# Hybrid transformer layer: gated convolution, capped softplus attention, MLP, paged cache

A Trainium2 kernel in raw Bass, and a series of changes to it. Each change is traced through the code, then its result is given.

The kernel runs one layer over 1024 prompt tokens and 64 sample tokens, with all engines in parallel and explicit semaphores between them. In the first phase PE, the scalar engine and the vector engine each loop `NPAIR` times over one shared list `order`, which interleaves eighteen dense input products (six kinds times three column chunks, in PSUM banks 0 to 2) with sixteen attention units that pass through logits, softplus, suffix sums, weights, turns and `av`. A second phase loops over the sample sequences two at a time, transposes cache pages through the `TURN` banks, and alternates `keys` and `values` on PE, the scalar engine and the vector engine. Projections, gates, the output product and the MLP follow, with fp32 operands split into a high and a low part. Counting semaphores, many with starting credits equal to the ring depth, order each buffer's writer, readers and next writer.

## The inputs

The reference program's inputs, by name, type and shape:

~~~text
x_prompt: float32 [1, 1024, 1024]
x_sample: float32 [8, 8, 1024]
cache_k: float32 [1, 80, 128, 8, 64]
cache_v: float32 [1, 80, 128, 8, 64]
state_conv: float32 [1, 8, 2, 512]
page_table: int32 [8, 8]
norm1_w: float32 [1, 1024]
w_in: float32 [1, 1024, 5120]
conv_w: float32 [1, 3, 512]
w_proj_conv: float32 [1, 512, 1024]
w_proj_attn: float32 [1, 512, 1024]
att_bias: float32 [1, 8]
w_out: float32 [1, 1024, 1024]
norm2_w: float32 [1, 1024]
w_up: float32 [1, 1024, 4096]
w_down: float32 [1, 4096, 1024]
norm_f_w: float32 [1024]
~~~

## The kernel

This version passes the check below. Parts that the changes do not touch are left out, as marked.

~~~python
from contextlib import ExitStack
import concourse.bass as bass
from concourse import mybir
F32 = mybir.dt.float32
F32R = mybir.dt.float32r
I32 = mybir.dt.int32
ALU = mybir.AluOpType
ACT = mybir.ActivationFunctionType
P = 128
EPS = 1e-6
Z_MAX = 40.0
MASKED = -1e30
Q, K, V, C, U, B = range(6)
GRAN = 4
N_CONST = 6
N_EARLY, N_STEPS = 5, 79
CONV_STEPS = 7
def ds(start, size):
    return bass.ds(start, size)
def hybrid_layer(nc, x_prompt, x_sample, cache_k, cache_v, state_conv, page_table, norm1_w, w_in, conv_w,
                 w_proj_conv, w_proj_attn, att_bias, w_out, norm2_w, w_up, w_down, norm_f_w,
                 y_prompt, y_sample, k_prompt, v_prompt, conv_prompt, k_sample, v_sample, conv_sample):
    _, SEQ, D = x_prompt.shape
    NSEQ, NEW, _ = x_sample.shape
    _, N_POOL, PAGE, NH, HD = cache_k.shape
    N_PAGES = page_table.shape[1]
    DC = state_conv.shape[3]
    D_FF = w_up.shape[2]
    SMP = NSEQ * NEW
    NTOK = SEQ + SMP
    KT = D // P
    NB = SEQ // P
    NPAIR = NH * HD // P
    PAST = N_PAGES * PAGE
    KEYS = PAST + SMP
    NQ = D_FF // D
    NITER = NSEQ // 2
    assert PAGE == P and 2 * HD == P and DC == NPAIR * P and NB == 8 and PAST == 8 * P and 2 * NEW * NSEQ == P
    CH = [(0, 364), (364, 728), (728, NTOK)]
    COL = {Q: 3 * DC, K: 3 * DC + D // 2, V: 3 * DC + D, C: DC, U: 2 * DC, B: 0}
    COL_GC, COL_GA = 3 * DC + 3 * NH * HD, 3 * DC + 3 * NH * HD + D
# ... lines 42 to 52 left out
    def rows(w):
        return w.rearrange("o (k p) n -> p (o k) n", p=P)
    win, wpc, wpa, wo, wup, wdn = map(rows, (w_in, w_proj_conv, w_proj_attn, w_out, w_up, w_down))
    ctx = ExitStack()
    with ctx:
        cursor = [(nc.sbuf_base + 31) // 32 * 32]
        def place(name, shape, dt, at=None):
            size = 4
            for n in shape[1:]:
                size *= n
            off = cursor[0] if at is None else at
            if at is None:
                cursor[0] += (size + 31) // 32 * 32
            return nc.alloc_sbuf_tensor_at(name, shape, dt, offset=off)
# ... lines 67 to 82 left out
        WIDE = KT * NTOK
# ... lines 84 to 97 left out
        CW = 364
# ... lines 99 to 101 left out
        CWB = -(-4 * CW // 32) * 32
        XIN = r4 + 4 * NTOK + CWB
# ... lines 104 to 108 left out
        NY = 3
        yst = [place(f"yst{s}", [P, D], F32, r1 + s * 4 * D) for s in range(NY)]
        sqf = place("sqf", [P, D], F32, r1 + NY * 4 * D)
        wfb = place("wfb", [P, D], F32, r2)
        cursor[0] = r2
        qs = place("qs", [P, NPAIR * SMP], F32)
        ks = place("ks", [P, NPAIR * SMP], F32)
        vs = place("vs", [SMP, NPAIR * P], F32)
        scratch = cursor[0]
        qh, ql = place("qh", [P, SEQ], F32R), place("ql", [P, SEQ], F32R)
        kh, kl = place("kh", [P, NTOK], F32R), place("kl", [P, NTOK], F32R)
        vhl = place("vhl", [P, NB * 2 * P], F32R)
        NV = 2 + SEQ + NSEQ * (2 + NEW)
        vcu = place("vcu", [P, NV], F32)
        NZ, NT = 4, 4
        zc = [place(f"zc{s}", [P, SEQ], F32) for s in range(NZ)]
        sp = [place(f"sp{s}", [P, SEQ], F32) for s in range(2)]
        th = [place(f"th{s}", [P, 512], F32R) for s in range(NT)]
        tl = [place(f"tl{s}", [P, 512], F32R) for s in range(NT)]
        stage = [place(f"stage{s}", [P, GRAN * P], F32) for s in range(2)]
        otmp = place("otmp", [P, 2 * P], F32)
        assert cursor[0] <= nc.sbuf_usable_end, cursor[0] - nc.sbuf_usable_end
        cursor[0] = scratch
        cache = [place(f"cache{s}", [P, GRAN * NPAIR * P], F32) for s in range(4)]
        ROWS = NPAIR * 2 * NEW
        NWIN = 2 * NPAIR
        WIN = P + 2 * NEW
# ... lines 136 to 146 left out
        def f32(t):
            return t.bitcast(F32)
        def blocks(t, n=P):
            return t.rearrange("p (k n) -> p k n", n=n)
        ps = ctx.enter_context(nc.psum_tensor("ps", [P, 8 * 512], F32))
        X_BANK = [2 + 2 * (b % 3) for b in range(NB + 1)]
        def bank(b, a=0, e=512):
            return ps[:, b * 512 + a:b * 512 + e]
        ZB, TURN, AVB = 3, 5, 7
        credits = []
        def sem(name, credit=0):
            s = ctx.enter_context(nc.semaphore(name))
            if credit:
                credits.append((s, credit))
            return s
# ... lines 162 to 217 left out
        UNITS = 2 * NB
        UNIT = [(h, t) for top in range(NB - 1, 0, -2) for h in range(2) for t in (top, top - 1)]
        def width(u):
            return (UNIT[u][1] + 1) * P
        def groups(u):
            n = width(u) // P
            return [(a, min(a + GRAN, n)) for a in range(0, n, GRAN)]
        order = []
        dense = iter([(k, c) for k in range(6) for c in range(3)])
        def dense_step():
            order.append(("dense", *next(dense)))
        def unit_slot(n):
            def has(u):
                return 0 <= u < UNITS
            if has(n + 1):
                order.append(("logits", n + 1))
            if has(n):
                order.append(("softplus", n))
            if has(n - 1):
                order.append(("suffix", n - 1))
            if has(n - 3):
                order.extend(("low", n - 3, j) for j in range(len(groups(n - 3))))
            if has(n + 1):
                order.append(("cap", n + 1))
            if has(n - 1):
                order.append(("weights", n - 1))
            if has(n - 4):
                order.append(("out", n - 4))
            if taps:
                order.append(taps.pop(0))
            dense_half(n)
            if has(n - 2):
                order.extend(("turn", n - 2, j) for j in range(len(groups(n - 2))))
            if has(n - 3):
                order.extend(("av", n - 3, j) for j in range(len(groups(n - 3))))
        FIRST, LAST = 2, UNITS + 3
        N_LATE = 8
        late, taps = [], []
        def work(n):
            return 2 * P + sum(width(u) for u in (n + 1, n - 1, n - 2, n - 3) if 0 <= u < UNITS)
        total = sum(work(n) for n in range(FIRST, LAST + 1))
        def dense_half(n):
            seen = sum(work(m) for m in range(FIRST, n + 1))
            while n >= FIRST and len(late) < 2 * N_LATE and seen * 2 * N_LATE >= (len(late) + 1) * total * 0.84:
                half = len(late) % 2
                chunk = next(dense) if half == 0 else late[-1][1:]
                late.append((("first_half", "second_half")[half], *chunk))
                if late[-1] == ("first_half", B, 1):
                    order.extend(taps)
                    taps.clear()
                order.append(late[-1])
                if late[-1] == ("first_half", B, 0):
                    taps.extend(("conv", w) for w in range(3))
        for _ in range(7):
            dense_step()
        order.append(("k_out", 0))
        unit_slot(-1)
        dense_step()
        order += [("k_out", 1), ("k_out", 2)]
        unit_slot(0)
        dense_step()
        unit_slot(1)
        dense_step()
        order += [("v_out", j) for j in range(3)]
        for n in range(2, LAST + 1):
            unit_slot(n)
        assert next(dense, None) is None
        TURNS = [e for e in order if e[0] in ("k_out", "v_out", "turn")]
        turn_no = {e: n for n, e in enumerate(TURNS)}
        N_TURN = len(TURNS)
        W_TURNS = [e for e in order if e[0] == "turn"]
        w_no = {e: n for n, e in enumerate(W_TURNS)}
        N_W = len(W_TURNS)
        assert N_TURN % 2 == 0 and N_W % NT == 0 and UNITS % NZ == 0
        N_DENSE = 18
        P1_DENSE = NPAIR * N_DENSE
        S_TURNS = 4 * GRAN + 3 + 2
        K_TURNS = 4 * GRAN
        BY_DVE = [t < 4 or t % 2 == 1 for t in range(4 * GRAN)]
        DVE_PAGES = sum(BY_DVE)
        ACT_PAGES = 4 * GRAN - DVE_PAGES
        def kct_copied(eng, j, t):
            if BY_DVE[t]:
                eng.wait_ge(kct_dve, j * DVE_PAGES + sum(BY_DVE[:t + 1]) + 2)
            else:
                eng.wait_ge(kct_act, j * ACT_PAGES + t + 1 - sum(BY_DVE[:t + 1]) + 2)
        def key_use(j):
            return 0 if isinstance(j, int) and j == 0 else j * 2 - 1
        def value_use(j, last):
            return 2 * NITER - 1 if last else j * 2 + 2
        def newest_keys(j, last):
            return j if last else j + 1
        def out_use(j):
            return 0 if isinstance(j, int) and j == 0 else j - 1
        def turns_before(j):
            return 0 if isinstance(j, int) and j == 0 else S_TURNS - K_TURNS
        def s_weights_turned(j, last):
            return j * S_TURNS + (K_TURNS if last else 2 * K_TURNS)
        def copy_keys(eng, j, between, dve, made, copy):
            last_wait = None
            for t in range(4 * GRAN):
# ... lines 319 to 321 left out
                if BY_DVE[t] == dve:
# ... lines 323 to 326 left out
                    eng.wait_ge(s_turned, j * S_TURNS - turns_before(j) + t + 1)
                    copy(blocks(kct[g % 2][:, :], 512)[:, :, a * P:(a + 1) * P], blocks(bank(TURN + t % 2))).then_inc(made, 1)
        def apart(eng):
            eng.sem_inc(passed, 1)
        def p1a_done(eng):
            eng.wait_ge(o_made, NPAIR * NB + 1)
            eng.wait_ge(dense_free, P1_DENSE + 3)
            eng.wait_ge(turned_used, NPAIR * N_W + NT)
            for s in range(2):
                eng.wait_ge(stage_out[s], 48 * NPAIR + 1)
            eng.wait_ge(cu_out, 16 * (1 + NSEQ) * NPAIR + 1)
# ... lines 338 to 340 left out
            def weight_tile(t, slot, views, wait):
                sp_.wait_ge(w_split, wait)
                apart(sp_)
                dst = blocks(raw[slot])
                for half, view in enumerate(views):
                    sp_.dma_start(dst[:, half * 4:half * 4 + 4, :], view).then_inc(raw_in[slot], 16)
            def halves(w, k0, col):
                return [w[:, k0 + 4 * s:k0 + 4 * s + 4, ds(col, P)] for s in range(2)]
# ... lines 349 to 455 left out
            def step(ins):
                steps[0] += 1
                ins.then_inc(const_step, 1)
                pool.wait_ge(const_step, steps[0])
# ... lines 460 to 474 left out
            def split_lo(s, t):
                pool.wait_ge(w_hi, t + 1)
                apart(pool)
                g.tensor_tensor(wl[s][:, :], raw[s][:, :], f32(wh[s][:, :]), ALU.subtract).then_inc(w_split, 1)
# ... lines 479 to 505 left out
            def p2_tile(j, n, used):
                split(j * 3 + (T0 + n // 2), n % 2, used)
                split_lo(n % 2, j * 6 + (2 * T0 + n))
            def p2_rest(j):
                p2_tile(j, 2, (gate_done, j * 12 + 3))
                p2_tile(j, 3, (gate_done, j * 12 + 6))
                p2_tile(j, 4, (proj_done, j * 6 + 3))
                p2_tile(j, 5, (gate_done, j * 12 + 9))
# ... lines 514 to 528 left out
        def _(pe):
# ... lines 530 to 538 left out
            def width_of(c):
                return CH[c][1] - CH[c][0]
# ... lines 541 to 551 left out
            def p1a(i):
                def turn_bank(e):
                    n = turn_no[e]
                    last = TURNS[n - 2]
                    if n < 2 or last[0] == "turn":
                        pe.wait_ge(tl_made, i * N_W + (n if n < 2 else w_no[last] + 1 + 1) + 1)
                    else:
                        pe.wait_ge(stage_made, i * 6 + 3 * (last[0] == "v_out") + last[1] + 1)
                    return TURN + n % 2
                for e in order:
                    if e[0] == "dense":
                        _, k, c = e
                        d = 3 * k + c
                        pe.wait_ge(w_split, i * 6 + k + 1 + 2)
                        pe.wait_ge(dense_free, i * N_DENSE + d + 1)
                        if k == Q:
                            pe.wait_ge(xl_done, -(-CH[c][1] // P))
                        product(bank(c, 0, width_of(c)), wh[k % 2], wl[k % 2], range(KT), xh, xl, CH[c]).then_inc(dense_done, 1)
                    elif e[0] == "first_half":
                        _, k, c = e
                        pe.wait_ge(w_split, i * 6 + k + 1 + 2)
                        pe.wait_ge(dense_free, i * N_DENSE + 3 * k + c + 1)
                        product(bank(c, 0, width_of(c)), wh[k % 2], wl[k % 2], range(KT // 2), xh, xl, CH[c], last=False)
                    elif e[0] == "second_half":
                        _, k, c = e
                        product(bank(c, 0, width_of(c)), wh[k % 2], wl[k % 2], range(KT // 2, KT), xh, xl, CH[c],
                                first=False).then_inc(dense_done, 1)
                    elif e[0] == "k_out":
                        tb = turn_bank(e) * 512
                        pe.wait_ge(dense_free, i * N_DENSE + 3 * K + 3 + 3)
                        for b in range(GRAN * e[1], min(GRAN * e[1] + GRAN, NB + 1)):
                            n = P if b < NB else SMP
                            out = ps[0:n, tb + (b % GRAN) * P:tb + (b % GRAN) * P + P]
                            mm(out, kh[:, b * P:b * P + n], identr[:, :], start=True, stop=False)
                            ins = mm(out, kl[:, b * P:b * P + n], identr[:, :], start=False, stop=True)
                        ins.then_inc(turn_full, 1)
                    elif e[0] == "v_out":
                        tb = turn_bank(e) * 512
                        pe.wait_ge(dense_free, i * N_DENSE + 3 * V + 3 + 3)
                        apart(pe)
                        for b in range(GRAN * e[1], min(GRAN * e[1] + GRAN, NB + 1)):
                            n = P if b < NB else SMP
                            ins = tr(ps[0:n, tb + (b % GRAN) * P:tb + (b % GRAN) * P + P], vcu[:, b * P:b * P + n], ident[:, :])
                        ins.then_inc(turn_full, 1)
                    elif e[0] == "logits":
                        u = e[1]
                        h, t = UNIT[u]
                        r = slice(h * HD, h * HD + HD)
                        pe.wait_ge(zc_ready, i * UNITS + u + 1)
                        if u == 0:
                            pe.wait_ge(dense_free, i * N_DENSE + 3 * K + 3 + 3)
                        for a in range(0, width(u), 512):
                            z = min(width(u), a + 512)
                            for m, (x, y) in enumerate(((qh, kh), (qh, kl), (ql, kh))):
                                ins = mm(ps[:, ZB * 512 + a:ZB * 512 + z], x[r, t * P:(t + 1) * P], y[r, a:z],
                                         start=(m == 0), stop=(m == 2))
                        ins.then_inc(z_full, 1)
                    elif e[0] == "turn":
                        u, (a, z) = e[1], groups(e[1])[e[2]]
                        tb = turn_bank(e)
                        if e[2] == 0:
                            pe.wait_ge(w_made, i * UNITS + u + 1)
                        for j in range(a, z):
                            ins = tr(bank(tb, (j - a) * P, (j - a + 1) * P), zc[u % NZ][:, j * P:(j + 1) * P], ident[:, :])
                        ins.then_inc(turn_full, 1)
# ... lines 617 to 632 left out
            with pe.Fori(0, NPAIR) as i:
                p1a(i)
            def keys(j, first):
                for g in range(4):
                    n, half = g // 2, g % 2
                    pe.wait_ge(page_in[g], key_use(j) * 64 + 64)
                    for a in range(GRAN):
                        t = g * GRAN + a
                        if t >= 2:
                            kct_copied(pe, j, t - 2)
                        else:
                            pe.wait_ge(so_made, out_use(j) * 2 + t + 1)
                        b = TURN + t % 2
                        for p in range(NPAIR):
                            ins = tr(bank(b, p * P, (p + 1) * P), cache[g][:, (a * NPAIR + p) * P:(a * NPAIR + p + 1) * P], ident[:, :])
                        ins.then_inc(s_turned, 1)
                        if g and a % 2:
                            logits(j, g - 1, a // 2)
                pe.wait_ge(new_z_read, j + 1)
                apart(pe)
                for w in range(NWIN):
                    if w == NWIN - 1:
                        logits(j, 3, 0)
                        logits(j, 3, 1)
                    p = w % NPAIR
                    ins = mm(bank(AVB, 0, SMP), qblk[:, w * P:(w + 1) * P], ks[:, p * SMP:(p + 1) * SMP],
                             start=(w == 0), stop=(w == NWIN - 1))
                ins.then_inc(new_z_full, 1)
# ... lines 661 to 676 left out
            def values(j, last):
                def turn_weights(t):
                    if t < 2:
                        kct_copied(pe, newest_keys(j, last), 4 * GRAN - 2 + t)
                    else:
                        pe.wait_ge(swt_made, j * 3 + 1)
                    apart(pe)
                    for b in range(GRAN * t, min(GRAN * (t + 1), N_PAGES + 1)):
                        m = P if b < N_PAGES else SMP
                        ins = tr(ps[0:m, (TURN + t % 2) * 512 + (b % GRAN) * P:(TURN + t % 2) * 512 + (b % GRAN) * P + P],
                                 zs_c[:, b * P:b * P + m], ident[:, :])
                    ins.then_inc(s_turned, 1)
                def page_sums(n, half):
                    g = 2 * n + half
                    if n == 0:
                        pe.wait_ge(swt_made, j * 3 + half + 1)
                    pe.wait_ge(page_in[g], value_use(j, last) * 64 + 64)
                    for a in range(GRAN):
                        at = (half * GRAN + a) * P + n * ROWS
                        ins = mm(ps[0:ROWS, n * 512:(n + 1) * 512], swT[:, at:at + ROWS],
                                 cache[g][:, a * NPAIR * P:(a + 1) * NPAIR * P], start=(half == 0 and a == 0), stop=False)
                    ins.then_inc(page_used, 1)
                def new_sum(n):
                    if n == 0:
                        pe.wait_ge(swt_made, j * 3 + 3)
                        apart(pe)
                    at = N_PAGES * P + n * ROWS
                    mm(ps[0:ROWS, n * 512:(n + 1) * 512], swT[0:SMP, at:at + ROWS], vs[:, :], start=False, stop=True).then_inc(so_full, 1)
                def turn_outputs(n):
                    pe.wait_ge(so_copied, j * 2 + n + 1)
                    apart(pe)
                    for p in range(NPAIR):
                        ins = tr(bank(TURN + n, p * ROWS, (p + 1) * ROWS), so[n][:, p * P:(p + 1) * P], ident[0:ROWS, 0:ROWS])
                    ins.then_inc(s_turned, 1)
                pe.wait_ge(s_w, j + 1)
                apart(pe)
                turn_weights(0)
                turn_weights(1)
                page_sums(0, 0)
                turn_weights(2)
                page_sums(0, 1)
                new_sum(0)
                page_sums(1, 0)
                turn_outputs(0)
                page_sums(1, 1)
                new_sum(1)
                turn_outputs(1)
# ... lines 724 to 809 left out
        def _(act):
            A = nc.scalar.activation
# ... lines 812 to 819 left out
            def root(b):
# ... lines 821 to 827 left out
                act.wait_ge(x_squared, b + 1)
                A(r[0:n, 1:2], r[0:n, 0:1], ACT.Sqrt, scale=1.0 / D, bias=eps[0:n, 0:1]).then_inc(x_root, 1)
            root(0)
            root(1)
            for b in range(NB + 1):
# ... lines 833 to 835 left out
                act.wait_ge(x_turned, b + 1)
                A(blocks(xh, NTOK)[:, :, b * P:b * P + n], blocks(ps[:, at:at + D])[:, :, 0:n], ACT.Copy).then_inc(xh_done, 1)
            act.wait_ge(xl_done, NB + 1)
            act.wait_ge(consts_in, 16 * N_CONST)
            def evac(i, d):
                k, (a, z) = d // 3, CH[d % 3]
                if k == Q:
                    z = min(z, SEQ)
                if k in (Q, K):
                    act.wait_ge(dense_done, i * N_DENSE + d + 1)
                    A((qh, kh)[k][:, a:z], bank(d % 3, 0, z - a), ACT.Copy, scale=HD ** -0.5 if k == Q else 1.0).then_inc(evac_hi, 1)
            def p1a(i):
                for e in order:
                    if e[0] in ("dense", "first_half"):
                        if 3 * e[1] + e[2] > 0:
                            evac(i, 3 * e[1] + e[2] - 1)
                    elif e[0] in ("k_out", "v_out"):
                        m = 3 * (e[0] == "v_out") + e[1]
                        s = m % 2
                        act.wait_ge(turn_full, i * N_TURN + turn_no[e] + 1)
                        act.wait_ge(stage_out[s], i * 48 + 16 * (m // 2) + 1)
                        if m >= 5:
                            act.wait_ge(v_made, i * 3 + m - 4)
                        n, w = (P, 512) if e[1] < 2 else (SMP, P)
                        tb = (TURN + turn_no[e] % 2) * 512
                        A(stage[s][0:n, 0:w], ps[0:n, tb:tb + w], ACT.Copy).then_inc(stage_made, 1)
                    elif e[0] == "softplus":
                        u = e[1]
                        act.wait_ge(zc_ready, i * UNITS + u + 1 + 1)
                        A(sp[u % 2][:, 0:width(u)], zc[u % NZ][:, 0:width(u)], ACT.Exp).then_inc(exp_done, 1)
                        act.wait_ge(exp_done, i * UNITS + u + 1)
                        A(sp[u % 2][:, 0:width(u)], sp[u % 2][:, 0:width(u)], ACT.Ln, bias=1.0).then_inc(sp_made, 1)
                    elif e[0] == "weights":
                        u = e[1]
                        act.wait_ge(arg_made, i * UNITS + u + 1)
                        A(zc[u % NZ][:, 0:width(u)], zc[u % NZ][:, 0:width(u)], ACT.Exp).then_inc(w_made, 1)
                    elif e[0] == "turn":
                        u, (a, z) = e[1], groups(e[1])[e[2]]
                        act.wait_ge(turn_full, i * N_TURN + turn_no[e] + 1)
                        act.wait_ge(turned_used, i * N_W + w_no[e] + 1)
                        A(th[w_no[e] % NT][:, 0:(z - a) * P], bank(TURN + turn_no[e] % 2, 0, (z - a) * P), ACT.Copy).then_inc(th_made, 1)
                    elif e[0] == "out":
                        u = e[1]
                        h, t = UNIT[u]
                        if u % 2 == 1:
                            act.wait_ge(turned_used, i * N_W + w_no[("turn", u, len(groups(u)) - 1)] + 1 + NT)
                            act.wait_ge(o_made, i * NB + u // 2 + 1)
                            r, o = slice(h * HD, h * HD + HD), slice(HD - h * HD, 2 * HD - h * HD)
                            A(otmp[r, :], ps[o, AVB * 512:AVB * 512 + 2 * P], ACT.Copy).then_inc(otmp_made, 1)
            act.preload_act_table_set("natural_log_exp_and_others")
            with act.Fori(0, NPAIR) as i:
                p1a(i)
            def keys(j, between=()):
                copy_keys(act, j, between, False, kct_act, lambda out, in_: A(out, in_, ACT.Copy))
            def softplus(j):
                act.wait_ge(s_zc, j + 1 + 1)
                A(sp_s[:, :], zs_c[:, :], ACT.Exp).then_inc(s_exp, 1)
                act.wait_ge(s_exp, j + 1)
                A(sp_s[:, :], sp_s[:, :], ACT.Ln, bias=1.0).then_inc(s_sp, 1)
            def weights(j):
                act.wait_ge(s_arg, j + 1)
                A(zs_c[:, :], zs_c[:, :], ACT.Exp).then_inc(s_w, 1)
            def values(j, last):
                for t in range(3):
                    n = P if t < 2 else SMP
                    w = 512 if t < 2 else P
                    act.wait_ge(s_turned, s_weights_turned(j, last) + t + 1)
                    A(swT[0:n, t * 512:t * 512 + w], ps[0:n, (TURN + t % 2) * 512:(TURN + t % 2) * 512 + w], ACT.Copy).then_inc(swt_made, 1)
                for n in range(2):
                    act.wait_ge(so_full, j * 2 + n + 1)
                    A(so[n][:, :], ps[0:ROWS, n * 512:(n + 1) * 512], ACT.Copy).then_inc(so_copied, 1)
            p1a_done(act)
            keys(0)
            with act.Fori(0, NITER - 1) as j:
                keys(j + 1, ((4, softplus), (7, weights)))
                values(j, False)
            softplus(NITER - 1)
            weights(NITER - 1)
            values(NITER - 1, True)
            act.wait_ge(so_made, 2 * NITER + 2)
            for k in range(KT):
                A(bh[:, k * NTOK:(k + 1) * NTOK], br[:, k * NTOK:(k + 1) * NTOK], ACT.Copy).then_inc(b_hi, 1)
            with act.Fori(0, KT // 2) as j:
                for h in range(2):
                    for k in range(2):
                        for c in range(3):
                            d = 6 * h + 3 * k + c
                            act.wait_ge(gate_done, j * 12 + d + 1)
                            act.wait_ge(m_made, j * 6 + 3 * h + c + 1)
                            A((sgc, sga)[k][:, CH[c][0]:CH[c][1]], bank(d % 2, 0, CH[c][1] - CH[c][0]), ACT.Sigmoid).then_inc(gate_free, 1)
            act.wait_ge(gate_done, 6 * KT)
            for c in range(3):
                (a, z) = CH[c]
                act.wait_ge(m_made, 3 * KT - 3 + c + 1 + 3)
                for k in (slice(0, KT // 2), slice(KT // 2, KT)):
                    A(blocks(mh, NTOK)[:, k, a:z], blocks(mg, NTOK)[:, k, a:z], ACT.Copy).then_inc(m_hi, 1)
            act.wait_ge(m_lo, 6)
            with act.Fori(0, KT // 2) as j:
                for h in range(2):
                    f = j * 2 + h
                    for g in range(3):
                        n = 3 * h + g
                        w = 512 if g < 2 else SMP
                        act.wait_ge(xt_turned, j * 6 + n + 1)
                        apart(act)
                        A(x1[:, ds(f * NTOK + g * 512, w)], bank(6 + n % 2, 0, w), ACT.Copy).then_inc(xt_free, 1)
                    for c in range(3):
                        n, (a, z) = 3 * h + c, CH[c]
                        act.wait_ge(step_free, j * 6 + n + 1 + 6)
                        apart(act)
                        A(yh[:, ds(f * NTOK + a, z - a)], x1[:, ds(f * NTOK + a, z - a)], ACT.Copy, scale=w2c[:, ds(f, 1)]).then_inc(y_hi, 1)
                        act.wait_ge(ssq_made, j * 6 + n + 1)
                        apart(act)
                        A(sqt[:, 0:z - a], x1[:, ds(f * NTOK + a, z - a)], ACT.Square).then_inc(sq_made, 1)
            for c in range(3):
                a, z = CH[c]
                act.wait_ge(rms_sum, c + 1)
                if c == 0:
                    act.wait_ge(xt_turned, 3 * KT)
                A(rms[:, a:z], bank(6 + c % 2, 0, z - a), ACT.Sqrt, scale=1.0 / D, bias=eps[:, 0:1]).then_inc(rms_root, 1)
            with act.Fori(0, NQ) as g:
                with act.Fori(0, KT // 2) as j:
                    for n in range(6):
# ... lines 959 to 963 left out
                        apart(act)
                        A(hh[:, ds((j * 2 + n // 3) * NTOK + a, z - a)], ts_[s][:, 0:z - a], ACT.Copy).then_inc(h_hi, 1)
            act.preload_act_table_set("sqrt_and_others")
            for b in range(NB + 1):
                n, r = (P if b < NB else SMP), stat[b]
                act.wait_ge(f_turned, b + 1)
                if b >= 1:
                    act.wait_ge(f_squared, b)
                A(sqf[0:n, :], ps[0:n, (b % 4) * 1024:(b % 4) * 1024 + D], ACT.Square, accum_out=r[0:n, 0:1]).then_inc(f_squared, 1)
                act.wait_ge(f_squared, b + 1)
                A(r[0:n, 1:2], r[0:n, 0:1], ACT.Sqrt, scale=1.0 / D, bias=eps[0:n, 0:1]).then_inc(f_root, 1)
        @block.vector
        def _(v):
            V_ = nc.vector
            v.wait_ge(const_step, N_EARLY)
            V_.tensor_copy(identr[:, :], ident[:, :]).then_inc(identr_made, 1)
            def scale_rows(b):
                n, r = (P if b < NB else SMP), stat[b]
# ... lines 982 to 984 left out
                V_.scalar_tensor_tensor(out=xr[0:n, b * D:(b + 1) * D], in0=xr[0:n, b * D:(b + 1) * D], scalar=r[0:n, 2:3],
                                        in1=w1b[0:n, :], op0=ALU.mult, op1=ALU.mult).then_inc(x_scaled, 1)
            v.wait_ge(w1_in, 16)
            scale_rows(0)
            for b in range(NB + 1):
# ... lines 990 to 993 left out
                V_.tensor_tensor(blocks(xl, NTOK)[:, :, b * P:b * P + n], blocks(ps[:, at:at + D])[:, :, 0:n],
                                 f32(blocks(xh, NTOK)[:, :, b * P:b * P + n]), ALU.subtract).then_inc(xl_done, 1)
            v.wait_ge(consts_in, 16 * N_CONST)
            SB = 2 + SEQ
            def evac(i, d):
                k, c = d // 3, d % 3
                a, z = CH[c]
                src = bank(c, 0, z - a)
                v.wait_ge(dense_done, i * N_DENSE + d + 1)
                at = i * NTOK
                if k == Q:
                    e = min(z, SEQ)
                    v.wait_ge(evac_hi, i * 6 + d + 1)
                    if c == 2:
                        V_.tensor_scalar(qs[:, ds(i * SMP, SMP)], bank(c, e - a, z - a), HD ** -0.5, None, ALU.mult).then_inc(qs_made, 1)
                    V_.scalar_tensor_tensor(out=ql[:, a:e], in0=bank(c, 0, e - a), scalar=HD ** -0.5, in1=f32(qh[:, a:e]),
                                            op0=ALU.mult, op1=ALU.subtract).then_inc(dense_free, 1)
                elif k == K:
                    v.wait_ge(evac_hi, i * 6 + d + 1)
                    if c == 2:
                        V_.tensor_copy(ks[:, ds(i * SMP, SMP)], bank(c, SEQ - a, z - a)).then_inc(ks_made, 1)
                    V_.tensor_tensor(kl[:, a:z], src, f32(kh[:, a:z]), ALU.subtract).then_inc(dense_free, 1)
                elif k == V:
                    if c == 0:
                        v.wait_ge(cu_out, i * (16 * (1 + NSEQ)) + 1)
                    V_.tensor_copy(vcu[:, a:z], src).then_inc(dense_free, 1)
                elif k == C:
                    V_.tensor_copy(br[:, ds(at + a, z - a)], src).then_inc(dense_free, 1)
                elif k == U:
                    if c == 0:
                        v.wait_ge(turn_full, i * N_TURN + turn_no[("v_out", 2)] + 1)
                        V_.memset(vcu[:, 0:2], 0.0).then_inc(pad_made, 1)
                    e = min(z, SEQ)
                    v.wait_ge(dense_free, i * N_DENSE + 3 * C + 3 + 3)
                    ins = V_.tensor_tensor(vcu[:, 2 + a:2 + e], ps[:, c * 512:c * 512 + e - a], br[:, ds(at + a, e - a)], ALU.mult)
                    if c == 2:
                        ins.then_inc(conv_step, 1)
                        x = c * 512 + e - a
                        ins = V_.tensor_tensor(vcu[:, SB:NV].rearrange("p (b x) -> p b x", x=2 + NEW)[:, :, 2:2 + NEW],
                                               ps[:, x:x + SMP].rearrange("p (b t) -> p b t", t=NEW),
                                               br[:, ds(at + SEQ, SMP)].rearrange("p (b t) -> p b t", t=NEW), ALU.mult)
                    ins.then_inc(dense_free, 1)
                elif k == B:
                    if c == 0:
                        v.wait_ge(conv_step, i * CONV_STEPS + CONV_STEPS)
                    V_.tensor_tensor(br[:, ds(at + a, z - a)], src, br[:, ds(at + a, z - a)], ALU.mult).then_inc(dense_free, 1)
            def conv(i, w):
                if w == 0:
                    v.wait_ge(dense_free, i * N_DENSE + 3 * U + 3 + 3)
                    v.wait_ge(state_in, i * (16 * NSEQ) + 16 * NSEQ)
                    v.wait_ge(pad_made, i + 1)
# ... lines 1045 to 1055 left out
            def p1a(i):
                for e in order:
# ... lines 1058 to 1071 left out
                    elif e[0] == "suffix":
                        u = e[1]
                        W = width(u)
# ... lines 1075 to 1110 left out
            def own_q(j):
                for n in range(2):
                    for h in range(2):
                        r = slice(h * HD, h * HD + HD)
                        dst = qblk[r, n * NPAIR * WIN:(n + 1) * NPAIR * WIN].rearrange("p (w x) -> p w x", x=WIN)[:, :, h * NEW:h * NEW + NEW]
                        src = qs[r, :].rearrange("p (w x) -> p w x", x=SMP)[:, :, ds(j * (2 * NEW) + n * NEW, NEW)]
                        V_.tensor_copy(dst, src).then_inc(qblk_made, 1)
            def capped(j):
                v.wait_ge(new_z_full, j + 1)
                V_.scalar_tensor_tensor(out=zs_c[:, PAST:KEYS], in0=bank(AVB, 0, SMP), scalar=bias_s[:, 0:1],
                                        in1=new_cap[:, ds(j * SMP, SMP)], op0=ALU.add, op1=ALU.min).then_inc(new_z_read, 1)
                V_.tensor_scalar(zs_c[:, 0:PAST], ps[:, ZB * 512:ZB * 512 + PAST], bias_s[:, 0:1], Z_MAX,
                                 ALU.add, ALU.min).then_inc(s_zc, 1)
            def keys(j, between=()):
                copy_keys(v, j, between, True, kct_dve, lambda out, in_: V_.tensor_copy(out, in_))
            def suffix(j):
                rev = sp_s[:, :][:, ::-1]
                v.wait_ge(s_sp, j + 1)
                V_.tensor_tensor_scan(rev, rev, rev, 0.0, ALU.add, ALU.bypass).then_inc(s_suffix, 1)
                v.wait_ge(s_suffix, j + 1)
                V_.tensor_tensor(zs_c[:, :], zs_c[:, :], sp_s[:, :], ALU.subtract).then_inc(s_arg, 1)
            def values(j, last):
                for n in range(2):
                    v.wait_ge(s_turned, s_weights_turned(j, last) + 3 + n + 1)
                    for h in range(2):
                        r = slice(h * HD, h * HD + HD)
                        step_ = ROWS + 2 * NEW
                        src = ps[r, (TURN + n) * 512:(TURN + n) * 512 + NPAIR * step_].rearrange("p (w x) -> p w x", x=step_)[:, :, h * NEW:h * NEW + NEW]
                        dst = blocks(br[r, :], NTOK)[:, NPAIR:2 * NPAIR, ds(j * (2 * NEW) + (SEQ + n * NEW), NEW)]
                        ins = V_.tensor_copy(dst, src)
                    ins.then_inc(so_made, 1)
            p1a_done(v)
            v.wait_ge(bias_in, 16 * (P // NEW))
            v.wait_ge(const_step, N_STEPS)
            V_.memset(qblk[:, :], 0.0).then_inc(qblk_zero, 1)
            v.wait_ge(qblk_zero, 1)
            own_q(0)
            keys(0)
            with v.Fori(0, NITER - 1) as j:
                capped(j)
                own_q(j + 1)
                keys(j + 1, ((4, suffix),))
                values(j, False)
            capped(NITER - 1)
            suffix(NITER - 1)
            values(NITER - 1, True)
            for k in range(KT):
                x = slice(k * NTOK, (k + 1) * NTOK)
                v.wait_ge(b_hi, k + 1)
                V_.tensor_tensor(bl[:, x], br[:, x], f32(bh[:, x]), ALU.subtract).then_inc(b_lo, 1)
            v.wait_ge(b_lo, KT)
            with v.Fori(0, KT // 2) as j:
                for h in range(2):
                    for c in range(3):
# ... lines 1165 to 1167 left out
                        v.wait_ge(proj_done, j * 6 + d + 1)
                        v.wait_ge(gate_free, j * 12 + 6 * h + c + 3 + 1 + 2)
                        V_.tensor_tensor(m, bank(2 + 2 * (d % 2), 0, w), sgc[:, a:z], ALU.mult).then_inc(gated_c, 1)
                        V_.tensor_tensor(sga[:, a:z], bank(3 + 2 * (d % 2), 0, w), sga[:, a:z], ALU.mult).then_inc(gated_a, 1)
                        v.wait_ge(gated_c, j * 6 + d + 1)
                        v.wait_ge(gated_a, j * 6 + d + 1)
                        V_.tensor_tensor(m, m, sga[:, a:z], ALU.add).then_inc(m_made, 1)
            for c in range(3):
                a, z = CH[c]
                for h, k in enumerate((slice(0, KT // 2), slice(KT // 2, KT))):
                    v.wait_ge(m_hi, 2 * c + h + 1)
                    V_.tensor_tensor(blocks(ml, NTOK)[:, k, a:z], blocks(mg, NTOK)[:, k, a:z], f32(blocks(mh, NTOK)[:, k, a:z]),
                                     ALU.subtract).then_inc(m_lo, 1)
            V_.memset(ssq[:, :], 0.0).then_inc(ssq_made, 1)
            with v.Fori(0, KT // 2) as j:
                for h in range(2):
                    f = j * 2 + h
                    for c in range(3):
                        n, (a, z) = 3 * h + c, CH[c]
                        x = x1[:, ds(f * NTOK + a, z - a)]
                        y = ds(f * NTOK + a, z - a)
                        v.wait_ge(xt_free, j * 6 + 3 * h + c + 1 + 2)
                        v.wait_ge(step_done, j * 6 + n + 1)
                        V_.tensor_tensor(x, bank(n, 0, z - a), x, ALU.add).then_inc(step_free, 1)
                        v.wait_ge(step_free, j * 6 + n + 1 + 6)
                        v.wait_ge(y_hi, j * 6 + n + 1)
                        V_.scalar_tensor_tensor(out=yl[:, y], in0=x, scalar=w2c[:, ds(f, 1)], in1=f32(yh[:, y]),
                                                op0=ALU.mult, op1=ALU.subtract).then_inc(y_lo, 1)
                        v.wait_ge(sq_made, j * 6 + n + 1)
                        v.wait_ge(ssq_made, j * 6 + n + 1)
                        V_.tensor_tensor(ssq[:, a:z], ssq[:, a:z], sqt[:, 0:z - a], ALU.add).then_inc(ssq_made, 1)
# ... lines 1199 to 1203 left out
            with v.Fori(0, NQ) as g:
                with v.Fori(0, KT // 2) as j:
                    def low(n):
                        a, z = CH[n % 3]
                        y = ds((j * 2 + n // 3) * NTOK + a, z - a)
                        v.wait_ge(h_hi, g * (3 * KT) + j * 6 + n + 1)
                        V_.tensor_tensor(hl[:, y], ts_[n % 2][:, 0:z - a], f32(hh[:, y]), ALU.subtract).then_inc(h_lo, 1)
                    for n in range(6):
                        a, z = CH[n % 3]
                        v.wait_ge(step_done, g * (6 * KT) + j * 6 + 3 * KT + n + 1)
                        V_.scalar_tensor_tensor(out=tt[n % 2][:, 0:z - a], in0=bank(n, 0, z - a), scalar=0.0, in1=rms[:, a:z],
                                                op0=ALU.max, op1=ALU.mult).then_inc(step_free, 1)
                        if n >= 1:
                            low(n - 1)
# ... lines 1218 to 1225 left out
            for b in range(NB + 1):
# ... lines 1227 to 1232 left out
                V_.scalar_tensor_tensor(out=yst[s][0:n, :], in0=ps[0:n, (b % 4) * 1024:(b % 4) * 1024 + D], scalar=r[0:n, 2:3],
                                        in1=wfb[0:n, :], op0=ALU.mult, op1=ALU.mult).then_inc(y_made, 1)
INPUTS = ["x_prompt", "x_sample", "cache_k", "cache_v", "state_conv", "page_table", "norm1_w", "w_in", "conv_w",
          "w_proj_conv", "w_proj_attn", "att_bias", "w_out", "norm2_w", "w_up", "w_down", "norm_f_w"]
def kernel(**inputs):
# ... lines 1238 to 1248 left out
    for name in INPUTS:
        a = np.ascontiguousarray(inputs[name])
        arrays["in_" + name] = a
        args.append(nc.dram_tensor("in_" + name, a.shape, mybir.dt.from_np(a.dtype), kind="ExternalInput").ap())
    for name, shape in shapes:
        args.append(nc.dram_tensor("out_" + name, shape, F32, kind="ExternalOutput").ap())
# ... lines 1255 to 1258 left out
~~~

## The check

Each version is built for the chip and then run in the instruction-level simulator with its race detector on. The run must end, and the outputs must be finite and agree with the reference within bounds. A version can fail by a data race (a PSUM bank conflict among them), a semaphore race, a deadlock, NaN or inf, wrong values, a read of memory that it has not written, or a refusal by the build. The simulator fills memory that was never written with NaN and refuses most reads of bytes that still belong to an earlier tile.

## Change 1, to the kernel above

~~~diff
--- before.py
+++ after.py
@@ -276,9 +276,10 @@
         order += [("k_out", 1), ("k_out", 2)]
         unit_slot(0)
         dense_step()
+        order.append(("v_out", 0))
         unit_slot(1)
         dense_step()
-        order += [("v_out", j) for j in range(3)]
+        order += [("v_out", 1), ("v_out", 2)]
         for n in range(2, LAST + 1):
             unit_slot(n)
         assert next(dense, None) is None
@@ -587,7 +588,7 @@
                         ins.then_inc(turn_full, 1)
                     elif e[0] == "v_out":
                         tb = turn_bank(e) * 512
-                        pe.wait_ge(dense_free, i * N_DENSE + 3 * V + 3 + 3)
+                        pe.wait_ge(dense_free, i * N_DENSE + 3 * V + (2 if e[1] == 0 else 3) + 3)
                         apart(pe)
                         for b in range(GRAN * e[1], min(GRAN * e[1] + GRAN, NB + 1)):
                             n = P if b < NB else SMP
~~~

The change moves the first `v_out` entry ahead of `unit_slot(1)` and the following `dense_step()`, and lets that entry wait for two evacuated V chunks instead of three. Two things are to be checked: whether the shorter `dense_free` wait covers every column of `vcu` that this entry transposes, and whether each engine can reach and pass the moved entry without waiting on work placed after it in `order`.

`evac` for V copies a chunk into `vcu[:, a:z]` and raises `dense_free`, which carries 3 credits. The chunks are columns 0 to 364, 364 to 728 and 728 to 1088. `v_out` 0 takes blocks 0 to 3, columns 0 to 512, and waits for 6 + 2 + 3 = 11 above `i * N_DENSE`, the count raised by chunk 7, (V, 1). Columns below 728 are then written, and chunk 8's copy starts at 728, clear of the read.

Chunk 7's product stands before `k_out` 1. The dense entry of chunk 8 also precedes the moved entry, so an engine that empties one entry late, as the vector `p1a` does with `evac(i, 3 * e[1] + e[2] - 1)`, has emptied chunk 7 by then.

`turn_no` stays 3, so `turn_bank` asks `stage_made` for `i * 6 + 2`, the copy of `k_out` 1. The scalar engine asks for `turn_full` 4, PE's own transposes, and `stage_out[1]` at 17, the store of `k_out` 1; with `m` = 3 it skips `v_made`. Each wait points to an earlier entry or to this entry's transposes and copies.

Verdict: it passes the check.

Result: the version passed the check.

## Change 2, to the kernel above

~~~diff
--- before.py
+++ after.py
@@ -115,12 +115,13 @@
         ks = place("ks", [P, NPAIR * SMP], F32)
         vs = place("vs", [SMP, NPAIR * P], F32)
         scratch = cursor[0]
-        qh, ql = place("qh", [P, SEQ], F32R), place("ql", [P, SEQ], F32R)
-        kh, kl = place("kh", [P, NTOK], F32R), place("kl", [P, NTOK], F32R)
+        q2 = [place(f"q2_{h}", [P, SEQ], F32R) for h in range(2)]
+        kh2 = [place(f"kh2_{h}", [P, NTOK], F32R) for h in range(2)]
+        kl = place("kl", [P, NTOK], F32R)
         vhl = place("vhl", [P, NB * 2 * P], F32R)
         NV = 2 + SEQ + NSEQ * (2 + NEW)
         vcu = place("vcu", [P, NV], F32)
-        NZ, NT = 4, 4
+        NZ, NT = 4, 3
         zc = [place(f"zc{s}", [P, SEQ], F32) for s in range(NZ)]
         sp = [place(f"sp{s}", [P, SEQ], F32) for s in range(2)]
         th = [place(f"th{s}", [P, 512], F32R) for s in range(NT)]
@@ -582,7 +583,9 @@
                         for b in range(GRAN * e[1], min(GRAN * e[1] + GRAN, NB + 1)):
                             n = P if b < NB else SMP
                             out = ps[0:n, tb + (b % GRAN) * P:tb + (b % GRAN) * P + P]
-                            mm(out, kh[:, b * P:b * P + n], identr[:, :], start=True, stop=False)
+                            for h in range(2):
+                                r = slice(h * HD, h * HD + HD)
+                                mm(out, kh2[h][r, b * P:b * P + n], identr[r, :], start=(h == 0), stop=False)
                             ins = mm(out, kl[:, b * P:b * P + n], identr[:, :], start=False, stop=True)
                         ins.then_inc(turn_full, 1)
                     elif e[0] == "v_out":
@@ -602,9 +605,9 @@
                             pe.wait_ge(dense_free, i * N_DENSE + 3 * K + 3 + 3)
                         for a in range(0, width(u), 512):
                             z = min(width(u), a + 512)
-                            for m, (x, y) in enumerate(((qh, kh), (qh, kl), (ql, kh))):
-                                ins = mm(ps[:, ZB * 512 + a:ZB * 512 + z], x[r, t * P:(t + 1) * P], y[r, a:z],
-                                         start=(m == 0), stop=(m == 2))
+                            out, q = ps[:, ZB * 512 + a:ZB * 512 + z], slice(t * P, (t + 1) * P)
+                            mm(out, q2[h][:, q], kh2[h][:, a:z], start=True, stop=False)
+                            ins = mm(out, q2[h][r, q], kl[r, a:z], start=False, stop=True)
                         ins.then_inc(z_full, 1)
                     elif e[0] == "turn":
                         u, (a, z) = e[1], groups(e[1])[e[2]]
@@ -843,7 +846,15 @@
                     z = min(z, SEQ)
                 if k in (Q, K):
                     act.wait_ge(dense_done, i * N_DENSE + d + 1)
-                    A((qh, kh)[k][:, a:z], bank(d % 3, 0, z - a), ACT.Copy, scale=HD ** -0.5 if k == Q else 1.0).then_inc(evac_hi, 1)
+                    for h in range(2):
+                        r, o = slice(h * HD, h * HD + HD), slice(HD - h * HD, 2 * HD - h * HD)
+                        src = bank(d % 3, 0, z - a)[r, :]
+                        if k == Q:
+                            ins = A(q2[h][r, a:z], src, ACT.Copy, scale=HD ** -0.5)
+                        else:
+                            A(kh2[h][o, a:z], src, ACT.Copy)
+                            ins = A(kh2[h][r, a:z], src, ACT.Copy)
+                    ins.then_inc(evac_hi, 1)
             def p1a(i):
                 for e in order:
                     if e[0] in ("dense", "first_half"):
@@ -1006,13 +1017,19 @@
                     v.wait_ge(evac_hi, i * 6 + d + 1)
                     if c == 2:
                         V_.tensor_scalar(qs[:, ds(i * SMP, SMP)], bank(c, e - a, z - a), HD ** -0.5, None, ALU.mult).then_inc(qs_made, 1)
-                    V_.scalar_tensor_tensor(out=ql[:, a:e], in0=bank(c, 0, e - a), scalar=HD ** -0.5, in1=f32(qh[:, a:e]),
-                                            op0=ALU.mult, op1=ALU.subtract).then_inc(dense_free, 1)
+                    for h in range(2):
+                        r, o = slice(h * HD, h * HD + HD), slice(HD - h * HD, 2 * HD - h * HD)
+                        ins = V_.scalar_tensor_tensor(out=q2[h][o, a:e], in0=bank(c, 0, e - a)[r, :], scalar=HD ** -0.5,
+                                                      in1=f32(q2[h][r, a:e]), op0=ALU.mult, op1=ALU.subtract)
+                    ins.then_inc(dense_free, 1)
                 elif k == K:
                     v.wait_ge(evac_hi, i * 6 + d + 1)
                     if c == 2:
                         V_.tensor_copy(ks[:, ds(i * SMP, SMP)], bank(c, SEQ - a, z - a)).then_inc(ks_made, 1)
-                    V_.tensor_tensor(kl[:, a:z], src, f32(kh[:, a:z]), ALU.subtract).then_inc(dense_free, 1)
+                    for h in range(2):
+                        r = slice(h * HD, h * HD + HD)
+                        ins = V_.tensor_tensor(kl[r, a:z], src[r, :], f32(kh2[h][r, a:z]), ALU.subtract)
+                    ins.then_inc(dense_free, 1)
                 elif k == V:
                     if c == 0:
                         v.wait_ge(cu_out, i * (16 * (1 + NSEQ)) + 1)
~~~

The change stacks high and low query parts per head in `q2`, duplicates high keys in `kh2`, makes the logits with two products, and sets `NT` to 3. Two things are to be checked: whether every row of `q2` and `kh2` is written before `evac_hi` and `dense_free` release its readers, and whether three `th` and `tl` slots free enough SBUF and are reused only after their readers finish.

For head h the scalar engine writes `q2[h][r, a:z]` and both halves of `kh2[h]`, and raises `evac_hi` after the second head. The vector engine waits for it, writes `q2[h][o, a:e]` and `kl`, and then raises `dense_free`. Every row has a writer ahead of the readers' wait.

The rings give up two 2048-byte tiles, 4096 bytes, against 4352 for the extra `NTOK`-wide tile. The copy of turn w waits for the release of turn w - 3, the slot's last user.

What decides is `k_out`, whose first entry stands before any logits. Its high product is now two matmuls, `mm(out, kh2[h][r, b * P:b * P + n], identr[r, :], start=(h == 0), stop=False)`, with operands at partitions 0 to 63 and 64 to 127: two row tiles. Both write the same 128 columns of one `TURN` bank, with no wait between them. The Trainium skill's TensorE page says that distinct row groups run concurrently, and its PSUM page that such writes to one bank and quadrant collide, with error 1004 from four fp32 columns on. The first block of `k_out` 0 is this unordered pair.

Verdict: it fails with a data race.

Result: the version failed with a data race.

~~~text
PsumBankConflict: PSUM bank conflict (core 0): PE WRITE(ps) and the earlier PE WRITE(ps) both use PSUM bank 5, partitions 0-31, and nothing orders them: the earlier instruction is PE instruction #241 and engine PE is only synchronized with PE instructions through #216. PSUM collision: two Tensor Engine matmuls from different row tiles (stationary operands at SBUF partitions 0 and 64, tiling mode 64x128) write the same PSUM bank quadrant (partitions 0-127 and 0-127) without ordering. The PE array runs different row tiles of one tiling mode concurrently; on trn2 this is NRT error 1004 (PSUM_COLLISION) at 4 or more fp32 columns per matmul and silently wrong sums at 1-2 columns. Order the two with a semaphore wait, or put them on different banks. (neuron-cc's scheduler fences such pairs, in a pass concourse does not run; Tile serializes the accesses to each PSUM bank.)
[cut]
~~~

## Change 3, to the kernel above

~~~diff
--- before.py
+++ after.py
@@ -120,7 +120,7 @@
         vhl = place("vhl", [P, NB * 2 * P], F32R)
         NV = 2 + SEQ + NSEQ * (2 + NEW)
         vcu = place("vcu", [P, NV], F32)
-        NZ, NT = 4, 4
+        NZ, NT = 4, 3
         zc = [place(f"zc{s}", [P, SEQ], F32) for s in range(NZ)]
         sp = [place(f"sp{s}", [P, SEQ], F32) for s in range(2)]
         th = [place(f"th{s}", [P, 512], F32R) for s in range(NT)]
@@ -587,7 +587,7 @@
                         ins.then_inc(turn_full, 1)
                     elif e[0] == "v_out":
                         tb = turn_bank(e) * 512
-                        pe.wait_ge(dense_free, i * N_DENSE + 3 * V + 3 + 3)
+                        pe.wait_ge(dense_free, i * N_DENSE + 3 * V + (2 if e[1] == 0 else 3) + 3)
                         apart(pe)
                         for b in range(GRAN * e[1], min(GRAN * e[1] + GRAN, NB + 1)):
                             n = P if b < NB else SMP
~~~

The change reduces the `th` and `tl` rings from four slots to three and lets the first `v_out` entry wait for two V chunks instead of three. Two things are to be checked: whether the `turned_used` waits with `NT` at 3 protect each slot without a circular wait between `turn` and `av`, and whether the shorter `dense_free` wait covers all columns of `vcu` transposed there.

Eight units have five to eight blocks, hence two groups, and eight have one, so `N_W` = 24, a multiple of 3, and `w_no[e] % NT` names the same slot in each pass. `turned_used` ends at `NPAIR * N_W + NT`, so it carries `NT` credits. The scalar copy of turn w waits for w + 1, which with 3 credits is the release of turn w - 3, the slot's last user.

`unit_slot` places the turns of unit n - 2 before `av` of unit n - 3. With two groups each, the copy of turn w + 3 waits for `av` of w, behind it in the list. PE is not held by that copy: for turn w + 3, `turn_bank` asks only for `tl_made` of w + 1, from the `low` entries earlier in the slot. PE goes on to `av` of w, whose `th` was copied a slot before, and frees the slot. No circle forms.

`v_out` 0 transposes blocks 0 to 3, columns 0 to 512. Its wait of 6 + 2 + 3 is reached when chunk 7 is evacuated, and by then `vcu` holds columns 0 to 728.

Verdict: it passes the check.

Result: the version passed the check.

## Change 4, on top of change 1

~~~diff
--- before.py
+++ after.py
@@ -258,7 +258,7 @@
         total = sum(work(n) for n in range(FIRST, LAST + 1))
         def dense_half(n):
             seen = sum(work(m) for m in range(FIRST, n + 1))
-            while n >= FIRST and len(late) < 2 * N_LATE and seen * 2 * N_LATE >= (len(late) + 1) * total * 0.84:
+            while n >= FIRST and len(late) < 2 * N_LATE and seen * 2 * N_LATE >= (len(late) + 1) * total * 0.8:
                 half = len(late) % 2
                 chunk = next(dense) if half == 0 else late[-1][1:]
                 late.append((("first_half", "second_half")[half], *chunk))
~~~

The change lowers the factor in `dense_half` from 0.84 to 0.8, so the late half products enter `order` earlier among the unit slots. Two things are to be checked: whether the `conv` taps still fall after the last U chunk is evacuated and before the first B chunk is, and whether the `dense_free` and `w_split` waits of the earlier halves depend only on work that precedes them in `order`.

Ten chunks precede slot 2, so the sixteen halves are chunks 10 to 17, and (B, 0) is halves 10 and 11. The slots' work sums to 293 blocks, so a half now falls due every 14.65 blocks instead of 15.38. Slot 7 places the second half of (U, 2); slot 8 places both halves of (B, 0); slot 9 places `conv` 0, then `conv` 1 and 2 through `order.extend(taps)`, then the first half of (B, 1). `conv` 0 waits for `dense_free` 18, which is chunk 14, (U, 2), with 3 credits. Emptied one entry late, (B, 0) comes after all taps, as its `conv_step` wait requires.

A first half of chunk d waits for `dense_free` d + 1, the evacuation of chunk d - 3. The chunks still come from the one iterator `dense`, and each second half stands before the next first half. `w_split` for B needs the `wh` slot last read by C, whose final half stands in slot 4; U needs the slot last read by V, done before slot 2. Units use banks 3 to 7, so nothing enters banks 0 to 2 between halves.

Verdict: it passes the check.

Result: the version passed the check.
